# A change to a kernel

A Trainium2 kernel in Tile. Each change is traced through the code before it is run; then its result is given, and at the end why.

## The inputs

From the reference program:

~~~python
D_MODEL = 2048
BATCH = 1
SEQ = 256
DEPTH = 1
CHUNK = 64
Q_BLOCK = 128
D_CONV = D_MODEL // 2
D_ATTN = D_MODEL - D_CONV
N_HEADS = 8
HEAD_DIM = D_ATTN // N_HEADS // 2
V_DIM = 2 * HEAD_DIM
CONV_WIDTH = 31
N_GROUPS = 4
EXPERTS_PER_GROUP = 8
N_EXPERTS = N_GROUPS * EXPERTS_PER_GROUP
TOP_K = 2
D_EXPERT = 512
D_Q = N_HEADS * 2 * HEAD_DIM
D_V = N_HEADS * V_DIM
D_IN = 2 * D_CONV + 2 * D_Q + D_V
EPS = 1e-6
kernel_name = "hymba_conformer_diffattn_hiermoe_block"
_drawn_inputs = setup_inputs
def setup_inputs(seed: int = 0) -> dict:
    key = jax.random.key(seed)
    ks = jax.random.split(key, 24)
    nrm = lambda k, shape, s: jax.random.normal(k, shape, jnp.float32) * s
    L = DEPTH
    return {
        "x": nrm(ks[0], (BATCH, SEQ, D_MODEL), 1.0),
        "norm1_g": 1.0 + nrm(ks[1], (L, D_MODEL), 0.02),
        "w_in": nrm(ks[2], (L, D_MODEL, D_IN), D_MODEL ** -0.5),
        "conv_dw_kernel": nrm(ks[3], (L, CONV_WIDTH, D_CONV), CONV_WIDTH ** -0.5),
        "conv_dw_bias": nrm(ks[4], (L, D_CONV), 0.02),
        "conv_ln_g": 1.0 + nrm(ks[5], (L, D_CONV), 0.02),
        "conv_ln_b": nrm(ks[6], (L, D_CONV), 0.02),
        "q_norm_g": 1.0 + nrm(ks[7], (L, 2, HEAD_DIM), 0.02),
        "k_norm_g": 1.0 + nrm(ks[8], (L, 2, HEAD_DIM), 0.02),
        "lambda_q1": nrm(ks[9], (L, HEAD_DIM), 0.1),
        "lambda_k1": nrm(ks[10], (L, HEAD_DIM), 0.1),
        "lambda_q2": nrm(ks[11], (L, HEAD_DIM), 0.1),
        "lambda_k2": nrm(ks[12], (L, HEAD_DIM), 0.1),
        "subln_g": 1.0 + nrm(ks[13], (L, V_DIM), 0.02),
        "w_out": nrm(ks[14], (L, D_CONV + D_V, D_MODEL), (D_CONV + D_V) ** -0.5),
        "norm2_g": 1.0 + nrm(ks[15], (L, D_MODEL), 0.02),
        "w_group": nrm(ks[16], (L, D_MODEL, N_GROUPS), D_MODEL ** -0.5),
        "b_group": nrm(ks[17], (L, N_GROUPS), 0.01),
        "w_router": nrm(ks[18], (L, N_GROUPS, D_MODEL, EXPERTS_PER_GROUP), D_MODEL ** -0.5),
        "b_router": nrm(ks[19], (L, N_GROUPS, EXPERTS_PER_GROUP), 0.01),
        "w_gate": nrm(ks[20], (L, N_EXPERTS, D_MODEL, D_EXPERT), D_MODEL ** -0.5),
        "w_up": nrm(ks[21], (L, N_EXPERTS, D_MODEL, D_EXPERT), D_MODEL ** -0.5),
        "w_down": nrm(ks[22], (L, N_EXPERTS, D_EXPERT, D_MODEL), D_EXPERT ** -0.5),
    }
def setup_inputs(seed=0):
    import zlib
    import numpy as np
    out = dict(_drawn_inputs(seed))
    spreads = {}
    factors = {'conv_ln_g': 7.878,
     'lambda_q1': 2.862,
     'lambda_k1': 4.396,
     'b_group': 26.112,
     'b_router': 15.378,
     'conv_ln_b': 6.842,
     'q_norm_g': 5.19,
     'k_norm_g': 4.46,
     'lambda_k2': 3.823,
     'subln_g': 7.346,
     'norm2_g': 3.041}
    for name, (base, spread) in spreads.items():
        noise = np.random.default_rng([zlib.crc32(name.encode()), seed]).standard_normal(out[name].shape)
        drawn = base * np.exp(spread * noise) if base else spread * noise
        out[name] = __import__('jax').numpy.asarray(drawn.astype(out[name].dtype))
    for name, factor in factors.items():
        out[name] = (out[name] * factor).astype(out[name].dtype)
    return out
~~~

## The kernel

This version passes the check below. Parts that the changes do not touch are left out, as marked.

~~~python
import math
from contextlib import ExitStack
import concourse.bass as bass
import concourse.tile as tile
from concourse import mybir
from concourse.bass import ds
from concourse._compat import with_exitstack
F32 = mybir.dt.float32
F32R = mybir.dt.float32r
BF = mybir.dt.bfloat16
I32 = mybir.dt.int32
U32 = mybir.dt.uint32
AF = mybir.ActivationFunctionType
ALU = mybir.AluOpType
AX = mybir.AxisListType
EPS = 1e-6
S, D = 256, 2048
NT = 2
# ... lines 19 to 25 stand in the diff
D_IN = 5120
C = 64
# ... lines 28 to 41 stand in the diff
         ("lng", 8), ("lnb", 8), ("wr", KB * 36), ("ck", 8 * TAPS)]
OFF, _o = {}, 0
for _n, _w in _COLS:
    OFF[_n] = (_o, _o + _w)
    _o += _w
NPAR = _o
@with_exitstack
def block_kernel(ctx, tc, x, xT, par, w_in, w_out, w_gu, w_dn, out):
    nc = tc.nc
    cst = ctx.enter_context(tc.tile_pool(name="cst", bufs=1))
    wp = ctx.enter_context(tc.tile_pool(name="wp", bufs=1))
    def pair(i, shape, dt=F32):
        return wp.tile(shape, dt, name=f"v{i}")
    def unit(i, shape, dt=F32):
        return wp.tile(shape, dt, name=f"u{i}")
    def stream(i, src):
        t = pair(i, [128, 2, 2048])
        nc.sync.dma_start(t, src)
        return t
    front = ExitStack()
# ... lines 62 to 68 stand in the diff
        a, b = OFF[n]
        return pr[:, a:b]
    RING, XH, XL, CY, OT, QZ, HC, KV = (0, 1), 2, 3, 4, 5, 6, 7, 8
    SP = (18, 19, 20)
    IN_PAIRS = [RING[0], CY, OT] + [RING[i % 2] for i in range(17)]
    OUT_PAIRS = [RING[(17 + i) % 2] for i in range(8)]
    xT_s = pair(RING[1], [128, KB, S])
# ... lines 76 to 85 stand in the diff
    win += [stream(IN_PAIRS[2], w_in[2])]
    jp = wk.tile([128, 128], F32, name=f"t{NTMP - 1}", bufs=1)
    nc.gpsimd.iota(jp, pattern=[[1, 128]], base=0, channel_multiplier=-1,
                   allow_small_or_imprecise_dtypes=True)
    ident = cst.tile([128, 128], F32, name="ident")
    nc.vector.tensor_scalar(ident, jp, 0.0, None, op0=ALU.is_equal)
    before = cst.tile([128, 128], BF, name="before")
    nc.vector.tensor_scalar(before, jp, 0.0, None, op0=ALU.is_gt)
    ones_b = cst.tile([128, 128], BF, name="ones_b")
    nc.vector.memset(ones_b, 1.0)
    mean_w = cst.tile([128, 128], F32, name="mean_w")
    nc.vector.memset(mean_w, 1.0 / DC)
    slots = cst.tile([128, C], F32, name="slots")
    nc.gpsimd.iota(slots, pattern=[[1, C]], base=1, channel_multiplier=0,
                   allow_small_or_imprecise_dtypes=True)
# ... lines 101 to 112 stand in the diff
        i = free_banks.pop(0)
        return i, pbank.tile([128, 512], F32, name=f"b{i}")
    def tmp(shape=(128, 512)):
        i = free_tmps.pop(0)
        return i, wk.tile(list(shape), F32, name=f"t{i}", bufs=1)
    def newton(y, v, h, eng):
        eng.tensor_tensor(h, y, y, op=ALU.mult)
        if eng is nc.gpsimd:
            eng.tensor_tensor(h, h, v, op=ALU.mult)
            eng.tensor_scalar(h, h, -0.5, 1.5, op0=ALU.mult, op1=ALU.add)
            eng.tensor_tensor(y, h, y, op=ALU.mult)
        else:
            eng.scalar_tensor_tensor(h, h, -0.5, v, op0=ALU.mult, op1=ALU.mult)
            eng.scalar_tensor_tensor(y, h, 1.5, y, op0=ALU.add, op1=ALU.mult)
    def rstd_act(ssq, n, tiles):
        v, y, h = tiles
        nc.vector.tensor_scalar(v, ssq, 1.0 / n, EPS, op0=ALU.mult, op1=ALU.add)
        nc.scalar.activation(h, ssq, AF.Sqrt, bias=eps_c, scale=1.0 / n)
# ... lines 131 to 133 left out
    def rstd_bits(ssq, n, y, name, eng):
        shape = [128, ssq.shape[1]]
        v, h = sm.tile(shape, F32, name=name + "v"), sm.tile(shape, F32, name=name + "h")
        i = sm.tile(shape, I32, name=name + "i")
        eng.tensor_scalar(v, ssq, 1.0 / n, EPS, op0=ALU.mult, op1=ALU.add)
        nc.vector.tensor_scalar(i, v.bitcast(I32), 1, None, op0=ALU.logical_shift_right)
        nc.vector.tensor_scalar(y.bitcast(I32), i, -1.0, float(0x5F3759DF), op0=ALU.mult, op1=ALU.add)
        for _ in range(3):
# ... lines 142 to 144 left out
    room = {"A": 0.0, "D": 0.0, "P": 0.0}
    now = 0
    def forward(u, kind):
        u["ready"], u["at"] = None, 0
        while True:
            try:
                u["n"] = next(u["g"])
            except StopIteration:
                u["end"] = True
                units.remove(u)
                return
            if u["n"][0] == "W":
                u["at"] = now + u["n"][1]
            elif u["n"][0] == "C":
# ... lines 159 to 161 left out
        if kind and kind != u["n"][0] and not (u["n"][0] == "P" and u["quick"]):
            u["at"] = max(u["at"], now + 1)
    def start(gen, prio, ready=None, quick=False):
        u = {"g": gen, "p": prio, "end": False, "quick": quick}
        units.append(u)
        units.sort(key=lambda x: x["p"])
        forward(u, None)
        u["ready"] = ready
        return u
    def may(u, kind):
        return (not u["end"] and u["n"][0] == kind and u["at"] <= now
                and (u["ready"] is None or u["ready"]()))
    def fill(spare):
        while taps and spare > 0:
            spare -= TAP
            room["D"] -= TAP
            taps.pop(0)()
    def vector_phase(a, d):
        room["A"] = min(room["A"], SAVE) + a + room["P"]
        room["D"] = min(room["D"], SAVE) + d + room["P"]
        room["P"] = 0.0
        fill(room["D"] - sum(u["n"][1] for u in units if may(u, "D")))
        for kind in "AD":
            for u in list(units):
                while may(u, kind) and len(free_tmps) >= u["n"][2] and room[kind] > -0.3:
                    room[kind] -= u["n"][1]
                    forward(u, kind)
        fill(room["D"])
    def tensor_phase(keep):
        for u in list(units):
# ... lines 192 to 202 stand in the diff
        k = 0
        while not done():
            vector_phase(IDLE, IDLE)
            keep_warm(IDLE_MM)
            tensor_phase(0)
            now += 1
            k += 1
            assert k < 1000, [(u["p"], u["n"]) for u in units]
    xh, xl = [pair(i, [128, KB, S], F32R) for i in (XH, XL)]
    def split_x(kb):
        g = pr[:, kb:kb + 1]
        nc.scalar.activation(xh[:, kb], xT_s[:, kb], AF.Copy, scale=g)
        nc.vector.scalar_tensor_tensor(xl[:, kb], xT_s[:, kb], g, xh[:, kb].bitcast(F32),
                                       op0=ALU.mult, op1=ALU.subtract)
    rstd1 = cst.tile([128, NT], F32, name="rstd1")
    nlam = cst.tile([128, 1], F32, name="nlam")
    qg = cst.tile([128, 2], F32, name="qg")
    def norm1():
        ssq1 = sm.tile([128, NT], F32, name="ssq1")
        yield "A", 1.9, 0
        junk = pair(KV, [128, 2, D])
        nc.scalar.activation(junk[:, 0], xs[:, 0], AF.Square, accum_out=ssq1[:, 0:1])
        nc.vector.scalar_tensor_tensor(junk[:, 1], xs[:, 1], 1.0, xs[:, 1], op0=ALU.mult,
                                       op1=ALU.mult, accum_out=ssq1[:, 1:2])
        yield "D", 2.4, 0
        rstd_bits(ssq1, D, rstd1, "n", nc.vector)
    def scalars():
        yield "D", 1.0, 1
        lam = P("lam").rearrange("p (a d) -> p a d", a=4)
        i, ljunk = tmp((128, HD))
# ... lines 233 to 236 left out
        free_tmps.append(i)
        lexp = sm.tile([128, 2], F32, name="lexp")
        nc.scalar.activation(lexp, ldot, AF.Exp)
        nc.vector.tensor_tensor(nlam, lexp[:, 1:2], lexp[:, 0:1], op=ALU.subtract)
        nc.vector.tensor_scalar(nlam, nlam, LAM_INIT, None, op0=ALU.subtract)
# ... lines 242 to 291 left out
    cy, ot, acts = {}, {}, {}
    def conv_norm():
# ... lines 294 to 318 left out
        ts = [tmp((128, S)) for _ in range(3)]
# ... lines 320 to 323 left out
        nc.vector.tensor_scalar(v, var[:, :S], EPS, None, op0=ALU.add)
# ... lines 325 to 327 left out
        free_tmps.append(ts[0][0])
        free_tmps.append(ts[2][0])
        cy2 = pair(CY, [128, 2, 8, S], F32R)
        cy["h"], cy["l"] = cy2[:, 0], cy2[:, 1]
        for g in range(4):
            acts["cy", g] = start(conv_out(g, cr), 0)
    def conv_out(g, cr):
        c2, gs = cacc[:, 2 * g:2 * g + 2], slice(2 * g, 2 * g + 2)
        yield "D", 0.6, 0
        nc.vector.tensor_tensor(c2, c2, cr[:, None].to_broadcast([128, 2, S]), op=ALU.mult)
        yield "A", 1.2, 0
# ... lines 339 to 341 left out
        nc.scalar.activation(cy["h"][:, gs], c2, AF.Copy)
        yield "D", 0.6, 0
        nc.vector.tensor_tensor(cy["l"][:, gs], c2, cy["h"][:, gs].bitcast(F32), op=ALU.subtract)
    esum = cst.tile([128, NT, 2, NH], F32, name="esum")
    rq = cst.tile([128, 2, NT, 4, 2], F32, name="rqs")
    def turn(y, ys):
        b0, tp = bank()
        for b in range(4):
            nc.tensor.transpose(tp[:, b * 128:(b + 1) * 128], y[:, b * 128:(b + 1) * 128], ident)
        free_tmps.append(ys)
        return b0, tp.rearrange("p (b t) -> p b t", b=4)
    def squares(ps, ssq, scale):
        i, sq = tmp()
        w = 512 // ssq.shape[1]
        for j in range(ssq.shape[1]):
            c = slice(j * w, (j + 1) * w)
            nc.scalar.activation(sq[:, c], ps[:, c], AF.Square, scale=scale(j), accum_out=ssq[:, j:j + 1])
        free_tmps.append(i)
    def queries(half, ps):
        ssq = sm.tile([128, NT * 8], F32, name="qs")
        hs = slice(4 * half, 4 * half + 4)
        ys = []
        for t in range(NT):
            yield "A", 2.9, 2
            i, y = tmp()
            nc.scalar.activation(y, ps[t][1], AF.Copy, scale=rstd1[:, t:t + 1])
            squares(ps[t][1], ssq[:, 8 * t:8 * t + 8], lambda j: rstd1[:, t:t + 1])
            free_banks.append(ps[t][0])
            if t == 1:
                rstd_bits(ssq, HD, rq[:, half].rearrange("p t h r -> p (t h r)"), "k", nc.gpsimd)
            yield "P", 1, 0.44
            b0, tv = turn(y, i)
            yield "A", 1.1, 0
            for r in range(2):
                p = slice(64 * r, 64 * r + 64)
                nc.scalar.activation(qz[r][p, hs, t * 128:(t + 1) * 128], tv[p], AF.Copy, scale=qg[p, 0:1])
            free_banks.append(b0)
    def keys(half, ps):
        ssq = sm.tile([128, NT * 8], F32, name="qs")
        hs = slice(4 * half, 4 * half + 4)
        for t in range(NT):
            yield "A", 2.3, 1
            squares(ps[t][1], ssq[:, 8 * t:8 * t + 8], lambda j: rstd1[:, t:t + 1])
        rk = rstd_bits(ssq, HD, sm.tile([128, NT * 8], F32, name="rk"), "k", nc.gpsimd)
        yield "W", 2
        ys = []
        for t in range(NT):
            yield "D", 0.65, 1
            ys.append(tmp())
            nc.vector.scalar_tensor_tensor(ys[t][1].rearrange("p (h d) -> p h d", d=HD),
                                           ps[t][1].rearrange("p (h d) -> p h d", d=HD), rstd1[:, t:t + 1],
                                           rk[:, 8 * t:8 * t + 8, None].to_broadcast([128, 8, HD]),
# ... lines 394 to 399 stand in the diff
        for t in range(NT):
            yield "A", 0.6, 0
            nc.scalar.activation(kT[:, hs, t * 128:(t + 1) * 128], tvs[t][1], AF.Copy, scale=P("kg"))
            free_banks.append(tvs[t][0])
    def values(half, ps):
        for t in range(NT):
            yield "A", 0.6, 0
            nc.scalar.activation(vt[:, t, half * 512:(half + 1) * 512], ps[t][1], AF.Copy,
                                 scale=rstd1[:, t:t + 1])
            free_banks.append(ps[t][0])
    def attend(t, g, s, st):
# ... lines 411 to 424 left out
        for r in range(2):
            yield "D", 1.0, 0
            b0, v = pv[r]
            nc.vector.memset(v[0:64, :, K - 64:K], NEG)
            nc.vector.tensor_reduce(nm[:, r, 0, :nh], v, axis=AX.X, op=ALU.max, negate=True)
# ... lines 430 to 432 left out
        for r in range(2):
            yield "A", 0.25 * nh + 0.6, 2 - r
            b0, v = pv[r]
            i, p = tmp()
# ... lines 437 to 443 left out
        yield "D", 1.4, 0
        (i0, p0), (i1, p1) = pe
# ... lines 446 to 449 left out
        for j in range(nh):
            nc.vector.scalar_tensor_tensor(p0[:, j], p1[:, j], c[:, 1, j:j + 1], p0[:, j],
                                           op0=ALU.mult, op1=ALU.add)
        free_tmps.append(i1)
        if s == t:
            st["rs0"] = sm.tile([128, 4], F32, name="rs0", bufs=4)
            nc.vector.reciprocal(st["rs0"], esum[:, t, 0, 4 * g:4 * g + 4])
# ... lines 457 to 459 left out
        for j in range(nh):
            for kt in range(nk):
                nc.tensor.transpose(tv[:, j, kt], p0[:, j, kt * 128:(kt + 1) * 128], ident)
        free_tmps.append(i0)
        yield "A", 0.6, 1
        i, at = tmp()
        nc.scalar.activation(at, tp, AF.Copy)
        free_banks.append(b0)
        av = at.rearrange("p (h k q) -> p h k q", k=nk, q=128)
        yield "P", int("po" not in st), 0.9
        if "po" not in st:
            st["po"] = bank()
        for j in range(nh):
            h = h0 + j
            o = st["po"][1][:, (s * nh + j) * 128:(s * nh + j + 1) * 128]
            for kt in range(nk):
                nc.tensor.matmul(o, av[:, j, kt], vt[:, kt, h * VD:(h + 1) * VD],
                                 start=kt == 0, stop=kt == nk - 1)
        free_tmps.append(i)
    def attend_norm(t, g, st):
        yield "A", 1.4, 1
        b0, po = st["po"]
        if not ot:
            ot2 = pair(OT, [128, 2, NH, S], F32R)
            ot["h"], ot["l"] = ot2[:, 0], ot2[:, 1]
        ssq = sm.tile([128, 4], F32, name="os")
        rs0 = st["rs0"]
        squares(po, ssq, lambda j: rs0[:, j:j + 1])
        ro = rstd_bits(ssq, VD, sm.tile([128, 4], F32, name="oy"), "o", nc.gpsimd)
        yield "W", 2
        yield "D", 0.8, 1
        nc.vector.tensor_tensor(ro, ro, rs0, op=ALU.mult)
        i, ob = tmp()
        nc.vector.tensor_tensor(ob.rearrange("p (h d) -> p h d", h=4), po.rearrange("p (h d) -> p h d", h=4),
                                ro[:, :, None].to_broadcast([128, 4, VD]), op=ALU.mult)
        free_banks.append(b0)
        yield "P", 1, 0.44
        b0, tv = turn(ob, i)
        hs, ts = slice(4 * g, 4 * g + 4), slice(t * 128, (t + 1) * 128)
        yield "A", 0.6, 0
        nc.scalar.activation(ot["h"][:, hs, ts], tv, AF.Copy, scale=qg[:, 1:2])
        yield "D", 0.65, 0
        nc.vector.scalar_tensor_tensor(ot["l"][:, hs, ts], tv, qg[:, 1:2], ot["h"][:, hs, ts].bitcast(F32),
                                       op0=ALU.mult, op1=ALU.subtract)
        free_banks.append(b0)
    ssq2 = cst.tile([128, NT, 4], F32, name="ssq2")
# ... lines 506 to 513 left out
    def square_h(n, t):
        yield "AD"[t], 0.65, 1
        hv, ssq = xs[:, t, n * 512:(n + 1) * 512], ssq2[:, t, n:n + 1]
# ... lines 517 to 522 left out
    def finish(n, t, ps):
        yield "D", 0.65, 0
        hv = xs[:, t, n * 512:(n + 1) * 512]
        nc.vector.tensor_tensor(hv, hv, ps[1], op=ALU.add)
        free_banks.append(ps[0])
        start(square_h(n, t), 0)
        yield "P", 1, 0.44
        b0, tp = bank()
        for b in range(4):
            nc.tensor.transpose(tp[:, b * 128:(b + 1) * 128], hv[:, b * 128:(b + 1) * 128], ident)
        yield "A", 0.6, 1
        i, hT = tmp((128, 4, 128))
        nc.scalar.activation(hT, tp.rearrange("p (b t) -> p b t", b=4), AF.Copy)
        free_banks.append(b0)
        yield "P", 0, 0.87
        for k4 in range(4):
            kb = 4 * n + k4
            nc.tensor.matmul(rl[t][:, :128], hT[:, k4], pr[:, wr0 + 36 * kb:wr0 + 36 * kb + 128],
                             start=kb == 0, stop=kb == KB - 1)
        free_tmps.append(i)
    steps = []
    for n in range(10):
        for c in range(4):
            for k in range(2):
                steps.append((("in", 4 * n + c), (xh, xl), 4 * c + 2 * k, k, ("in", n),
                              c == 0 and k == 0, c == 3 and k == 1))
    at = 0
    for i, part in enumerate(PARTS):
        nck = 2 if part == "c" else 1
        for n in range(4):
            for c in range(nck):
                for k in range(2):
                    steps.append((("out", at), part, (4 if part == 1 else 0) + 4 * c + 2 * k, k, ("out", i, n),
                                  c == 0 and k == 0, c == nck - 1 and k == 1))
                at += 1
    wts = {("in", 2 * i + k): w[:, k] for i, w in enumerate(win) for k in range(2)}
    streams = [("in", i, IN_PAIRS[i], w_in[i]) for i in range(3, 20)]
    streams += [("out", i, OUT_PAIRS[i], w_out[i]) for i in range(8)]
    last_user = {i: -9 for i in SP}
    halves = {}
# ... lines 563 to 578 stand in the diff
            t = stream(u, src)
            wts[name, 2 * i], wts[name, 2 * i + 1] = t[:, 0], t[:, 1]
    done = {}
    def evacuated(name):
        return name in done and done[name]["end"]
    ps = {}
# ... lines 585 to 590 stand in the diff
                need = [("cy", kb0 // 2)] if lhs == "c" else [("n", t, lhs) for t in range(NT)]
                idle_until(lambda: all(u in acts and acts[u]["end"] for u in need))
                if pk[1] == 2 and not rl:
                    if len(free_banks) < 5:
                        idle_until(lambda: len(free_banks) >= 5)
                    rl = [bank()[1] for _ in range(NT)]
                lhs = (cy["h"], cy["l"]) if lhs == "c" else (ot["h"], ot["l"])
            if j == 0:
                split(0)
                split(1)
            ahead = 2 if j + 2 < 96 else 1
            while nsplit < min(j + ahead, len(steps) - 1):
                nsplit += 1
                if nsplit > 1:
                    split(nsplit)
            if j == SC_AT:
                acts["sc"] = start(scalars(), 0)
            if j == NORM1_AT:
                acts["n1"] = start(norm1(), 0)
            vector_phase(PACE_A, PACE_V)
            if first:
# ... lines 612 to 625 stand in the diff
                continue
            if pk[0] == "in":
                kind, half = ORDER[pk[1]]
                gen = {"c": gated, "q": queries, "k": keys, "v": values}[kind](half, ps[pk])
                acts[kind, half] = start(gen, 1, lambda: "n1" in acts and acts["n1"]["end"] and acts["sc"]["end"])
                if kind == "v":
                    g = half
                    for t in range(NT):
                        st = {}
                        subs = [start(attend(t, g, s, st), 2 + g, lambda g=g: all(
                            acts[x, g]["end"] for x in "qkv") and len(free_tmps) >= 3) for s in range(t + 1)]
                        acts["n", t, g] = start(attend_norm(t, g, st), 2 + g,
                                                lambda subs=subs: all(u["end"] for u in subs))
            elif pk[1] < 2:
# ... lines 640 to 646 stand in the diff
    def small(n, name, dt=F32):
        return cst.tile([128, NT, n], dt, name=name)
    def bc(v, n):
        return v.to_broadcast([128, NT, n])
    sst = cst.tile([128, NT], F32, name="sst")
    nc.vector.tensor_reduce(sst, ssq2, axis=AX.X, op=ALU.add)
    rstd2 = rstd_act(sst, D, [cst.tile([128, NT], F32, name="r2" + x) for x in "vyh"])
    lg = small(36, "lg")
    for t in range(NT):
        nc.vector.scalar_tensor_tensor(lg[:, t], rl[t][:, :36], rstd2[:, t:t + 1], P("rb"),
                                       op0=ALU.mult, op1=ALU.add)
    gl = lg[:, :, 0:NG]
    gm, geq, gf, goh = small(1, "gm"), small(NG, "geq"), small(1, "gf"), small(NG, "goh")
    nc.vector.tensor_reduce(gm, gl, axis=AX.X, op=ALU.max)
    nc.vector.tensor_tensor(geq, gl, bc(gm, NG), op=ALU.is_equal)
# ... lines 662 to 683 stand in the diff
    nc.tensor.matmul(cnt[:, NE:2 * NE], before, A[:, 1], start=False, stop=True)
    nc.tensor.matmul(cnt[:, 2 * NE:3 * NE], ones_b, A[:, 0], start=True, stop=False)
    nc.tensor.matmul(cnt[:, 2 * NE:3 * NE], ones_b, A[:, 1], start=False, stop=True)
    keep_warm(WARM2)
# ... lines 688 to 694 stand in the diff
        cmax = cst.tile([128, 1], F32, name="cmax")
        nc.vector.tensor_reduce(cmax, cnt[:, 2 * NE:3 * NE], axis=AX.X, op=ALU.max)
        nc.vector.tensor_copy(cmaxi, cmax)
        gd, ge, gs, gw = small(NG, "gd"), small(NG, "ge"), small(1, "gs"), small(1, "gw")
        nc.vector.tensor_tensor(gd, gl, bc(gm, NG), op=ALU.subtract)
        nc.scalar.activation(ge, gd, AF.Exp)
        nc.vector.tensor_reduce(gs, ge, axis=AX.X, op=ALU.add)
        nc.vector.reciprocal(gw, gs)
        dm, ex, e1, r1, w1, w2 = (small(1, "dm"), small(1, "ex"), small(1, "e1"), small(1, "r1"),
                                  small(1, "w1"), small(1, "w2"))
        nc.vector.tensor_tensor(dm, top[:, :, 1:2], top[:, :, 0:1], op=ALU.subtract)
        nc.scalar.activation(ex, dm, AF.Exp)
        nc.vector.tensor_scalar(e1, ex, 1.0, None, op0=ALU.add)
# ... lines 708 to 721 stand in the diff
    uses = {"tp": rest[:2], "gu": rest[2:4], "dn": rest[4:]}
    def ps_of(use):
        uses[use].append(uses[use].pop(0))
        return pbank.tile([128, 512], F32, name=f"b{uses[use][-1]}")
    ek = ctx.enter_context(tc.tile_pool(name="ek", bufs=1))
# ... lines 727 to 735 stand in the diff
        for t in range(NT):
            nc.tensor.matmul(ps[:, 0:4], dg[:, t].rearrange("p i c -> p (i c)"), wc(t), start=t == 0, stop=t == 1)
        sv = ek.tile([128, 2], F32, name="sv", bufs=3)
        for i in range(2):
            h = slice(64 * i, 64 * i + 64)
            nc.vector.tensor_copy(sv[h], ps[h, 2 * i:2 * i + 2])
        return sv
    def gather(dg, tT, k0, n):
        tp = ps_of("tp")
        tv = tp[:, :n * 128].rearrange("p (k c) -> p k c", k=n)
        for k in range(n):
            for t in range(NT):
                nc.tensor.matmul(tv[:, k], xs[:, t, (k0 + k) * 128:(k0 + k + 1) * 128],
                                 dg[:, t].rearrange("p i c -> p (i c)"), start=t == 0, stop=t == 1)
        nc.vector.tensor_tensor(tT[:, k0:k0 + n], tv,
                                g2v[:, k0:k0 + n, None].to_broadcast([128, n, 2 * C]), op=ALU.mult)
    hy = None
    ny = 0
    def gate_up(tT, chunk, sv, after_chunk=None):
        hid = ek.tile([128, DE], F32, name="hid")
        gu = [ps_of("gu") for _ in range(2)]
        for c in range(8):
            for i in range(2):
                w = chunk(i, c).rearrange("p (k g f) -> p k g f", g=2, k=2)
                for k2 in range(2):
                    kb = 2 * c + k2
                    for g in range(2):
                        h = 64 * (g ^ i)
                        nc.tensor.matmul(gu[i][h:h + 64], tT[:, kb, i * C:(i + 1) * C], w[:, k2, g],
                                         start=kb == 0, stop=kb == KB - 1, skip_group_check=True)
            if after_chunk is not None:
# ... lines 767 to 769 left out
        for i in range(2):
            own, other = slice(64 * i, 64 * i + 64), slice(64 - 64 * i, 128 - 64 * i)
# ... lines 772 to 782 left out
    def flip_weights(dg):
        td = ps_of("tp")
        for t in range(NT):
            nc.tensor.transpose(td[:, t * 128:(t + 1) * 128], dg[:, t].rearrange("p i c -> p (i c)"), ident)
        dwT = ek.tile([128, NT, 128], F32R, name="dwT", bufs=2)
        nc.scalar.activation(dwT, td[:, :256].rearrange("p (t q) -> p t q", t=NT), AF.Copy)
# ... lines 789 to 791 left out
    def down(hT, wd, between=None):
        ps = ps_of("dn")
        for f in range(4):
# ... lines 795 to 798 left out
            if between is not None:
                between(f)
        return ps
    def two_parts(y, ps, sv, a, b):
        nc.scalar.activation(y[:, 0, a:b], ps[:, :b - a], AF.Copy, scale=sv[:, 0:1])
        nc.vector.scalar_tensor_tensor(y[:, 1, a:b], ps[:, :b - a], sv[:, 0:1], y[:, 0, a:b].bitcast(F32),
                                       op0=ALU.mult, op1=ALU.subtract)
    def weigh(ps, sv):
        nonlocal hy, ny
        if hy is None:
# ... lines 809 to 813 left out
    def scatter(y, dwT, base, n, a=0, b=512, use="gu"):
        ns = slice(n * 512 + a, n * 512 + b)
        for t in range(NT):
            ps = ps_of(use)
            for k in range(2):
                nc.tensor.matmul(ps[:, :b - a], dwT[:, t], y[:, k, a:b], start=k == 0, stop=k == 1)
# ... lines 820 to 826 stand in the diff
    def next_pair():
        nonlocal ne
        i = E_RING[ne % len(E_RING)]
        ne += 1
        if i not in cells:
            cells[i] = pair(i, [128, 2, 2048])
        return cells[i]
    def source(x):
        kind, p, j = x
        return w_dn[p, j] if kind == "dn" else w_gu[p, j]
    def load(x):
        kind, p, j = x
        halves = len(E_RING) <= ne < len(E_RING) + HALVES or x == ("gu", NP - 1, 7)
        t = next_pair()
        for i in range(2):
            chunks[2 * p + i, j + 8 * (kind == "dn")] = t[:, i]
            if halves:
                nc.sync.dma_start(t[:, i], source(x)[:, i])
# ... lines 845 to 851 stand in the diff
    late = todo.pop(11)
    for n, x in enumerate(todo[:len(E_RING)]):
        if n == 7:
            for i, u in enumerate((18, 20)):
                chunks[i, 11] = unit(u, [128, 2048])
                nc.sync.dma_start(chunks[i, 11], source(late)[:, i])
        load(x)
    todo = todo[len(E_RING):]
    def load_next(*_):
        if len(todo) > 1:
            load(todo.pop(0))
        elif todo:
# ... lines 864 to 869 left out
    def store(n, a=0, b=512):
        ns = slice(n * 512 + a, n * 512 + b)
        for t in range(NT):
            (nc.sync, nc.scalar)[t].dma_start(ov[t][:, ns], acc[t][:, ns])
    def new_tT():
        return unit(19, [128, KB, 2 * C])
# ... lines 876 to 893 left out
    base = [xs[:, t] for t in range(NT)]
    for p in range(NP):
        last = p == NP - 1
# ... lines 897 to 910 left out
        if p > 0:
            base = acc
# ... lines 913 to 929 left out
        ps = ps_of("dn")
# ... lines 931 to 945 left out
    with tc.If(n_max > C):
        pe_ = cst.tile([128, 2, NT], F32, name="pe_")
        we_ = cst.tile([128, NT, 2, 2], F32, name="we_")
        posv = pos.rearrange("p t (q i) -> p t q i", i=2)
        WRv = WR.rearrange("p t (q i) c -> p t q i c", i=2)
        with tc.For_i(0, NP, 1) as q:
            for j in range(2):
                for i in range(2):
                    nc.vector.tensor_copy(we_[:, :, i], WRv[:, :, ds(q, 1), j].rearrange("p t o c -> p t (o c)"))
# ... lines 955 to 961 stand in the diff
                        gather(dg, tT, 4 * g, 4)
                    gu = []
                    for c in range(4):
                        w = pair(E_RING[c], [128, 2, 2048])
                        for k in range(2):
                            nc.sync.dma_start(w[:, k], w_gu[ds(q, 1), 2 * c + k, :, j].rearrange("o p c -> (o p) c"))
                            gu.append(w[:, k])
                    ts = [stream(E_RING[4 + n], w_dn[ds(q, 1), n].rearrange("o p k c -> (o p) k c"))
                          for n in range(4)]
                    dwT = flip_weights(dg)
                    hid = gate_up(tT, lambda i, c: gu[c], lambda: sv)
                    hT = flip_hidden(hid)
                    for n in range(4):
                        scatter(weigh(down(hT, [ts[n][:, j]] * 2), sv), dwT, acc, n)
                    nc.vector.tensor_scalar(pe_, pe_, 2.0 * C, None, op0=ALU.subtract)
        for t in range(NT):
            nc.sync.dma_start(ov[t], acc[t])
def layout(x, norm1_g, w_in, conv_dw_kernel, conv_dw_bias, conv_ln_g, conv_ln_b,
# ... lines 980 to 983 left out
    x = np.asarray(x).reshape(S, D)
    def blk(v):
        return np.asarray(v).reshape(-1, 128).T
    def rep(v):
        v = np.asarray(v).reshape(1, -1)
        return np.repeat(v, 128, axis=0)
    wr = np.concatenate([np.asarray(w_group)[0],
                         np.asarray(w_router)[0].transpose(1, 0, 2).reshape(D, NE)], axis=1)
    parts = {
# ... lines 993 to 997 left out
        "lam": np.concatenate([rep(lambda_q1), rep(lambda_k1), rep(lambda_q2), rep(lambda_k2)], axis=1),
        "rb": np.concatenate([rep(b_group), rep(b_router)], axis=1),
        "wr": wr.reshape(KB, 128, 36).transpose(1, 0, 2).reshape(128, -1),
    }
    par = np.concatenate([parts[n] for n, _ in _COLS], axis=1)
    xT = x.T.reshape(KB, 128, S).transpose(1, 0, 2).reshape(128, KB * S)
    col = np.arange(D_IN).reshape(-1, 256)
    first = {"q": 8, "k": 12, "v": 16}
# ... lines 1006 to 1022 left out
def kernel(**inputs):
# ... lines 1024 to 1027 left out
    for name, a in zip(_INS, layout(**inputs)):
        arrays[f"in_{name}_dram"] = a
        args.append(nc.dram_tensor(f"in_{name}_dram", a.shape, mybir.dt.from_np(a.dtype),
                                   kind="ExternalInput").ap())
# ... lines 1032 to 1036 left out
~~~

## The check

Each version is built for the chip and then run in the instruction-level simulator with its race detector on. The run must end, and the outputs must be finite and agree with the reference within bounds. A version can fail by a data race, a semaphore race, a deadlock, NaN or inf, wrong values, a read of memory that it has not written, or a refusal by the build. The simulator fills memory that was never written with NaN and refuses most reads of bytes that still belong to an earlier tile. Tile gives a tile its slot at its first write; tiles of one tag take their slots in the order in which the code first writes them, while other ready work may be reordered; a deadlock over slots is found when the kernel is built. The race detector takes semaphore waits and drains, with what follows from them, as order. Queue order serves between TensorE's matmuls and transposes, except in the row-tile case below; on another engine it does not order a compute instruction's write after an earlier compute instruction's read, whatever the distance. It also counts as data races, when nothing orders them, two engines on one PSUM bank and 32-partition quadrant, reads included; two matmuls from different row tiles of one tiling mode into one bank and quadrant; and two Pool instructions in which different Q7 cores both read or both write the same 16 partitions, the cores being counted from each operand's start partition. A wait on an engine's compute instruction covers its earlier compute instructions. Most reads of SBUF or PSUM bytes last written under another tensor's name are refused, padding included.

## Change 1, to the kernel above

~~~diff
--- before.py
+++ after.py
@@ -19,7 +19,7 @@
 KB = D // 128
 DC = 1024
 TAPS = 31
-ORDER = [('c', 0), ('c', 1), ('c', 2), ('k', 0), ('k', 1), ('q', 0), ('c', 3), ('v', 0), ('q', 1), ('v', 1)]
+ORDER = [('c', 0), ('c', 1), ('c', 2), ('k', 0), ('k', 1), ('q', 0), ('v', 0), ('c', 3), ('q', 1), ('v', 1)]
 NH, HD, VD = 8, 64, 128
 NE, NG, EPG = 32, 4, 8
 DE = 512
@@ -28,14 +28,14 @@
 LAM_INIT = 0.8 - 0.6 * math.exp(-0.3 * 0)
 NEG = -1.0e30
 PACE_A, PACE_V = 1.3, 1.25
-PARTS = (0, 1, "c")
+PARTS = (0, "c", 1)
 TAP = 0.38
 IDLE = 2.5
 SC_AT = 4
 PIECES = ((0, 256), (256, 384), (384, 512))
 HALVES = 4
 IDLE_MM = 2
-WARM, WARM2 = 12, 3
+WARM0, WARM, WARM2 = 11, 12, 3
 SAVE, NTMP, NORM1_AT = 0.0, 6, 5
 MANUAL = {mybir.EngineType.PE, mybir.EngineType.Activation, mybir.EngineType.DVE, mybir.EngineType.Pool}
 _COLS = [("g1", 16), ("g2", 16), ("lam", 4 * HD), ("qg", 1), ("kg", 1), ("sg", 1), ("rb", 36), ("cb", 8),
@@ -62,7 +62,6 @@
     pr = front.enter_context(tc.tile_pool(name="prm", bufs=1)).tile([128, NPAR], F32, name="pr")
     p1 = OFF["g2"][1]
     nc.scalar.dma_start(pr[:, :p1], par[:, :p1])
-    nc.scalar.dma_start(pr[:, p1:], par[:, p1:])
     wk = front.enter_context(tc.tile_pool(name="wk", bufs=2))
     sm = front.enter_context(tc.tile_pool(name="sm", bufs=2))
     def P(n):
@@ -76,10 +75,15 @@
     xTv = xT.rearrange("p (k t) -> p k t", k=KB)
     win = [pair(IN_PAIRS[i], [128, 2, 2048]) for i in range(2)]
     for q in range(4):
-        nc.sync.dma_start(xT_s[:, 4 * q:4 * q + 4], xTv[:, 4 * q:4 * q + 4])
         for p in range(2):
             cs = slice(p * 1024, (p + 1) * 1024)
+            if q == 0:
+                nc.sync.dma_start(xT_s[:, 2 * p:2 * p + 2], xTv[:, 2 * p:2 * p + 2])
+            elif p == 0:
+                nc.sync.dma_start(xT_s[:, 4 * q:4 * q + 4], xTv[:, 4 * q:4 * q + 4])
             nc.sync.dma_start(win[q // 2][:, q % 2, cs], w_in[q // 2][:, q % 2, cs])
+        if q == 1:
+            nc.sync.dma_start(pr[:, p1:], par[:, p1:])
     xs = cst.tile([128, NT, D], F32, name="xs")
     for t in range(NT):
         nc.sync.dma_start(xs[:, t], x[t * 128:(t + 1) * 128])
@@ -101,12 +105,13 @@
     back = cst.tile([128, NT, EPG], F32, name="back")
     nc.gpsimd.iota(back, pattern=[[0, NT], [1, EPG]], base=-EPG, channel_multiplier=0,
                    allow_small_or_imprecise_dtypes=True)
-    place = cst.tile([128, NT, EPG], U32, name="place")
-    nc.gpsimd.iota(place, pattern=[[0, NT], [1, EPG]], base=0, channel_multiplier=0)
+    place = cst.tile([128, NT, NE], U32, name="place")
+    nc.gpsimd.iota(place, pattern=[[0, NT], [1, NE]], base=0, channel_multiplier=0)
     dummy = cst.tile([128, 1], F32, name="dummy")
     g2v = cst.tile([128, KB], F32, name="g2v")
     eps_c = cst.tile([128, 1], F32, name="eps_c")
     nc.vector.memset(eps_c, EPS)
+    nc.scalar.activation(dummy, eps_c, AF.Copy)
     pbank = ctx.enter_context(tc.tile_pool(name="pbank", bufs=1, space=bass.MemoryType.PSUM))
     free_banks, free_tmps = list(range(8)), list(range(NTMP))
     def bank():
@@ -192,11 +197,12 @@
             while may(u, "P") and len(free_banks) - u["n"][1] >= keep:
                 room["P"] += u["n"][2]
                 forward(u, "P")
-    def keep_warm(n):
+    def keep_warm(n, w=None):
         if n and free_banks:
             i, ps = bank()
             for _ in range(n):
-                nc.tensor.matmul(ps[:, :128], ident, ident, start=True, stop=True)
+                w = ident if w is None else w
+                nc.tensor.matmul(ps[:, :128], w, w, start=True, stop=True)
             free_banks.append(i)
     def idle_until(done):
         nonlocal now
@@ -394,6 +400,7 @@
                                            op0=ALU.mult, op1=ALU.mult)
             free_banks.append(ps[t][0])
         tvs = []
+        yield "W", 1
         for t in range(NT):
             yield "P", 1, 0.44
             tvs.append(turn(ys[t][1], ys[t][0]))
@@ -563,16 +570,23 @@
     nsplit = 0
     def split(j):
         key, lhs, _, k, _, _, _ = steps[j]
-        if key[0] == "in" and key[1] < 4:
-            for kb in range(4 * key[1] + 2 * k, 4 * key[1] + 2 * k + 2):
+        kx = range(4 * key[1] + 2 * k, 4 * key[1] + 2 * k + 2) if key[0] == "in" and key[1] < 4 else ()
+        if j > 0:
+            for kb in kx:
                 split_x(kb)
         i = min(SP if j < 96 else SP[1:], key=lambda x: last_user[x])
         assert last_user[i] < now
         last_user[i] = j
         sp = unit(i, [128, 2, 2, 512], F32R)
         w = wts[key].rearrange("p (k c) -> p k c", k=4)[:, 2 * k:2 * k + 2]
-        nc.scalar.activation(sp[:, 0], w, AF.Copy)
-        nc.vector.tensor_tensor(sp[:, 1], w, sp[:, 0].bitcast(F32), op=ALU.subtract)
+        if j == 0:
+            for k2, kb in enumerate(kx):
+                split_x(kb)
+                nc.scalar.activation(sp[:, 0, k2], w[:, k2], AF.Copy)
+                nc.vector.tensor_tensor(sp[:, 1, k2], w[:, k2], sp[:, 0, k2].bitcast(F32), op=ALU.subtract)
+        else:
+            nc.scalar.activation(sp[:, 0], w, AF.Copy)
+            nc.vector.tensor_tensor(sp[:, 1], w, sp[:, 0].bitcast(F32), op=ALU.subtract)
         halves[j] = sp
         if k == 1 and key[1] % 2 and streams:
             name, i, u, src = streams.pop(0)
@@ -585,6 +599,7 @@
     acts["cn"] = start(conv_norm(), 0, lambda: conv_left[0] < 31)
     manual = ExitStack()
     manual.enter_context(tc.manual_schedule(engines=MANUAL))
+    keep_warm(WARM0, mean_w)
     if True:
         for j, (key, lhs, kb0, k, pk, first, last) in enumerate(steps):
             if key[0] == "out":
@@ -612,14 +627,36 @@
                 if len(free_banks) < 2:
                     idle_until(lambda: len(free_banks) >= 2)
                 ps[pk] = [bank() for _ in range(NT)]
-            for k2 in range(2):
-                for t in range(NT):
-                    ts = slice(t * 128, (t + 1) * 128)
-                    o, sp = ps[pk][t][1], halves[j]
-                    lh, ll = lhs[0][:, kb0 + k2, ts], lhs[1][:, kb0 + k2, ts]
-                    nc.tensor.matmul(o, lh, sp[:, 0, k2], start=first and k2 == 0, stop=False)
-                    nc.tensor.matmul(o, lh, sp[:, 1, k2], start=False, stop=False)
-                    nc.tensor.matmul(o, ll, sp[:, 0, k2], start=False, stop=last and k2 == 1)
+            def products(j, tiles):
+                _, _, kb0, _, pk, first, last = steps[j]
+                for k2 in range(2):
+                    for t in tiles:
+                        ts = slice(t * 128, (t + 1) * 128)
+                        o, sp = ps[pk][t][1], halves[j]
+                        lh, ll = lhs[0][:, kb0 + k2, ts], lhs[1][:, kb0 + k2, ts]
+                        nc.tensor.matmul(o, lh, sp[:, 0, k2], start=first and k2 == 0, stop=False)
+                        nc.tensor.matmul(o, lh, sp[:, 1, k2], start=False, stop=False)
+                        nc.tensor.matmul(o, ll, sp[:, 0, k2], start=False, stop=last and k2 == 1)
+            if j >= len(steps) - 2:
+                if j == len(steps) - 2:
+                    split(j + 1)
+                    nsplit = j + 1
+                    products(j, [0])
+                    products(j + 1, [0])
+                    tensor_phase(2)
+                    now += 1
+                    start(finish(pk[2], 0, ps[pk][0]), 1, quick=True)
+                else:
+                    products(j - 1, [1])
+                    tensor_phase(0)
+                    now += 1
+                    vector_phase(PACE_A, PACE_V)
+                    products(j, [1])
+                    tensor_phase(0)
+                    now += 1
+                    start(finish(pk[2], 1, ps[pk][1]), 1, quick=True)
+                continue
+            products(j, range(NT))
             tensor_phase(2)
             now += 1
             if not last:
@@ -640,7 +677,7 @@
                 start(add_part(pk[2], ps[pk]), 1)
             else:
                 for t in range(NT):
-                    start(finish(pk[2], t, ps[pk][t]), 1, quick=True)
+                    start(finish(pk[2], t, ps[pk][t]), 1, quick=pk[2] == 3)
         nc.scalar.activation(dummy, eps_c, AF.Sqrt)
         idle_until(lambda: not units)
     keep_warm(WARM)
@@ -662,22 +699,18 @@
     nc.vector.tensor_tensor(geq, geq, back[:, :, :NG], op=ALU.mult)
     nc.vector.tensor_reduce(gf, geq, axis=AX.X, op=ALU.min)
     nc.vector.tensor_tensor(goh, back[:, :, :NG], bc(gf, NG), op=ALU.is_equal)
-    pick = cst.tile([128, NT, NG, EPG], F32, name="pick")
-    goh4 = goh[:, :, :, None].to_broadcast([128, NT, NG, EPG])
-    nc.vector.tensor_tensor(pick, lg[:, :, NG:].rearrange("p t (g e) -> p t g e", g=NG), goh4, op=ALU.mult)
-    el, top, idx = small(EPG, "el"), small(8, "top"), small(8, "idx", U32)
-    nc.vector.tensor_reduce(el, pick.rearrange("p t g e -> p t e g"), axis=AX.X, op=ALU.add)
+    el, top, idx = small(NE, "el"), small(8, "top"), small(8, "idx", U32)
+    nc.vector.tensor_scalar(goh, goh, -1.0, -NEG, op0=ALU.add, op1=ALU.mult)
+    nc.vector.tensor_tensor(el.rearrange("p t (g e) -> p t g e", g=NG), lg[:, :, NG:].rearrange("p t (g e) -> p t g e", g=NG),
+                            goh[:, :, :, None].to_broadcast([128, NT, NG, EPG]), op=ALU.add)
     for t in range(NT):
         nc.vector.max(top[:, t], el[:, t])
     for t in range(NT):
         nc.vector.max_index(idx[:, t], top[:, t], el[:, t])
-    oh1, oh2, a8 = small(EPG, "oh1"), small(EPG, "oh2"), small(EPG, "a8")
-    nc.vector.tensor_tensor(oh1, place, bc(idx[:, :, 0:1], EPG), op=ALU.is_equal)
-    nc.vector.tensor_tensor(oh2, place, bc(idx[:, :, 1:2], EPG), op=ALU.is_equal)
-    nc.vector.tensor_tensor(a8, oh1, oh2, op=ALU.add)
-    A = small(NE, "A", BF)
-    nc.vector.tensor_tensor(A.rearrange("p t (g e) -> p t g e", g=NG), goh4,
-                            a8[:, :, None, :].to_broadcast([128, NT, NG, EPG]), op=ALU.mult)
+    oh1, oh2, A = small(NE, "oh1"), small(NE, "oh2"), small(NE, "A", BF)
+    nc.vector.tensor_tensor(oh1, place, bc(idx[:, :, 0:1], NE), op=ALU.is_equal)
+    nc.vector.tensor_tensor(oh2, place, bc(idx[:, :, 1:2], NE), op=ALU.is_equal)
+    nc.vector.tensor_tensor(A, oh1, oh2, op=ALU.add)
     cnt = bank()[1]
     nc.tensor.matmul(cnt[:, 0:NE], before, A[:, 0], start=True, stop=True)
     nc.tensor.matmul(cnt[:, NE:2 * NE], ones_b, A[:, 0], start=True, stop=False)
@@ -688,7 +721,6 @@
     pos = small(NE, "pos")
     nc.vector.scalar_tensor_tensor(pos, cnt[:, :2 * NE].rearrange("p (t e) -> p t e", t=NT), 1.0, A,
                                    op0=ALU.add, op1=ALU.mult)
-    W = small(NE, "W")
     WR = cst.tile([128, NT, NE, 2], F32, name="WR")
     cmaxi = cst.tile([128, 1], I32, name="cmaxi")
     def combine_weights():
@@ -708,14 +740,11 @@
         nc.vector.reciprocal(r1, e1)
         nc.vector.tensor_tensor(w1, r1, gw, op=ALU.mult)
         nc.vector.tensor_tensor(w2, w1, ex, op=ALU.mult)
-        c8, d8 = small(EPG, "c8"), small(EPG, "d8")
-        nc.vector.tensor_tensor(c8, oh1, bc(w1, EPG), op=ALU.mult)
-        nc.vector.tensor_tensor(d8, oh2, bc(w2, EPG), op=ALU.mult)
-        nc.vector.tensor_tensor(c8, c8, d8, op=ALU.add)
-        nc.vector.tensor_tensor(W.rearrange("p t (g e) -> p t g e", g=NG), goh4,
-                                c8[:, :, None, :].to_broadcast([128, NT, NG, EPG]), op=ALU.mult)
+        nc.vector.tensor_tensor(oh1, oh1, bc(w1, NE), op=ALU.mult)
+        nc.vector.tensor_tensor(oh2, oh2, bc(w2, NE), op=ALU.mult)
+        nc.vector.tensor_tensor(oh1, oh1, oh2, op=ALU.add)
         r2 = rstd2[:, :, None].to_broadcast([128, NT, NE])
-        nc.vector.tensor_tensor(WR[:, :, :, 0], W, r2, op=ALU.mult)
+        nc.vector.tensor_tensor(WR[:, :, :, 0], oh1, r2, op=ALU.mult)
         nc.vector.tensor_copy(WR[:, :, :, 1], r2)
     front.close()
     rest = free_banks + [i for i in range(8) if i not in free_banks]
@@ -727,9 +756,8 @@
     acc = None
     def dispatch(pc):
         dg = ek.tile([128, NT, 2, C], F32, name="dg", bufs=2)
-        for t in range(NT):
-            for i in range(2):
-                nc.vector.tensor_scalar(dg[:, t, i], slots, pc(t, i), None, op0=ALU.is_equal)
+        nc.vector.tensor_tensor(dg, slots[:, None, None, :].to_broadcast([128, NT, 2, C]),
+                                pc[:, :, :, None].to_broadcast([128, NT, 2, C]), op=ALU.is_equal)
         return dg
     def slot_scalars(dg, wc):
         ps = ps_of("tp")
@@ -820,7 +848,7 @@
             nc.vector.tensor_tensor(acc[t][:, ns], base[t][:, ns], ps[:, :b - a], op=ALU.add)
     ov = out.rearrange("(t p) d -> t p d", p=128)
     NP = NE // 2
-    E_RING = [XH, XL, QZ, KV, HC, OT, RING[1], CY, RING[0]]
+    E_RING = [XH, XL, HC, QZ, KV, CY, RING[1], OT, RING[0]]
     chunks = {}
     ne = 0
     cells = {}
@@ -845,7 +873,7 @@
         if not halves:
             nc.sync.dma_start(t, source(x))
     def dispatch_pair(p):
-        return dispatch(lambda t, i: pos[:, t, 2 * p + i:2 * p + i + 1])
+        return dispatch(pos[:, :, 2 * p:2 * p + 2])
     def pair_scalars(dg, p):
         return slot_scalars(dg, lambda t: WR[:, t, 2 * p:2 * p + 2].rearrange("p e c -> p (e c)"))
     todo = [x for p in range(NP) for x in [("gu", p, j) for j in range(8)] + [("dn", p, n) for n in range(4)]]
@@ -955,7 +983,7 @@
                     nc.vector.tensor_scalar(pe_[:, i], posv[:, :, ds(q, 1), j].rearrange("p t o -> p (t o)"),
                                             float((i + 1) * C), None, op0=ALU.subtract)
                 with tc.For_i(0, (S - C + 2 * C - 1) // (2 * C), 1) as s:
-                    dg = dispatch(lambda t, i: pe_[:, i, t:t + 1])
+                    dg = dispatch(pe_.rearrange("p i t -> p t i"))
                     sv = slot_scalars(dg, lambda t: we_[:, t].rearrange("p i c -> p (i c)"))
                     tT = new_tT()
                     for g in range(4):
~~~

### Trace

1. The diff, hunk by hunk.
- ORDER swaps `('c', 3)` and `('v', 0)`. PARTS becomes `(0, "c", 1)`. WARM0 = 11 is new.
- The second parameter DMA into `pr[:, p1:]` moves to the sync queue. `xT_s` quarter 0 is loaded in two halves.
- `place` widens to NE columns. A `Copy` activation of `eps_c` into `dummy` is added.
- `keep_warm` takes an operand. `keys` yields one more "W".
- `split(0)` is done block by block.
- `keep_warm(WARM0, mean_w)` runs at the head of the manual schedule.
- The matmuls move into `products`, and the last two steps get their own order, with a `split(j + 1)`.
- `finish` takes `quick=pk[2] == 3`.
- The router uses 32-wide masks (el, oh1, oh2, A), and W, pick and a8 go.
- `dispatch` becomes one broadcast compare. E_RING is permuted.

2. ORDER and PARTS. The out steps follow PARTS: part 0 gives 4 x 1 x 2 = 8 steps (80 to 87), "c" gives 4 x 2 x 2 = 16 (88 to 103), and part 1 gives 8 (104 to 111), so there are 112 steps. The expression `(4 if part == 1 else 0)` still picks heads 4 to 7. Index 2 is now part 1, and `if pk[1] == 2 and not rl` fires at step 104. The host packing that must follow the same order is in left-out lines and is not judged.

3. Loads. Does every part of `xT_s`, `win` and `pr` still get written? For q = 0, p = 0 and 1 write blocks 0:2 and 2:4; for q = 1 to 3, blocks 4q to 4q+4. `win[q // 2][:, q % 2, cs]` is unchanged. `pr[:, p1:]` is written at q = 1, once. All are tracked tile writes.

4. Small additions. `nc.scalar.activation(dummy, eps_c, AF.Copy)` follows `nc.vector.memset(eps_c, EPS)`, so its input is written. `keep_warm(WARM0, mean_w)` reads a tile that `nc.vector.memset(mean_w, 1.0 / DC)` fills, and its product goes to a bank that is then freed. A 128 x 128 fp32 pair matches the previous ident case.

5. `split(0)`. kx = range(0, 2), so k2 = 0 and 1 write `sp[:, 0, k2]` and `sp[:, 1, k2]`. That covers all of [128, 2, 2, 512]. For j > 0, `split_x` runs first as before.

6. The last two steps. How far has `nsplit` advanced when j = 110? The unchanged loop is `while nsplit < min(j + ahead, len(steps) - 1)`, with `ahead = 2 if j + 2 < 96 else 1`.
- j = 0: the bound is 2; nsplit passes 1 without a call (already split) and calls split(2).
- j = 93: the bound is 95, so nsplit = 95. j = 94: ahead = 1 and the bound is 95, so nothing. j = 95: split(96).
- j = 109: the bound is min(110, 111) = 110, so split(110).
- j = 110: the bound is min(111, 111) = 111, so split(111) is called here, before `vector_phase`.

Then the new branch, `if j == len(steps) - 2: split(j + 1)`, calls split(111) a second time in the same step.

7. Which slots does the second call take? For j >= 96 only `SP[1:]`, that is u19 and u20, are used. Before step 110's loop the two slots hold 109 (call it Y) and 110 (call it X). The first split(111) takes the minimum, 109, so Y gets 111. The second sees 111 and 110 and takes X, which holds the halves of step 110. At that point `products(110, ...)` has not been issued at all.

8. Does the assertion stop it? It demands `last_user[i] < now`, so 110 < now. `now += 1` ran once for each of steps 0 to 109, giving 110, plus one for each turn of `idle_until`. With no idle turn at all the assertion would raise during the build. Idle turns are likely: step 88 must wait for the convolution's output, whose taps at 0.38 each compete with attention for a vector allowance of 1.25 a step. The tap count is partly in left-out lines, so this is an estimate. With one idle turn the check passes and the second split proceeds.

9. What then happens on X? `unit(19 or 20, ...)` comes from `wp` with bufs=1, so the new tile needs the slot of the old one. Its first write, `nc.scalar.activation(sp[:, 0], w, AF.Copy)`, must wait until every accessor of the old tile is finished. `halves[111]` now names the new tile, while `halves[110]` still names the old one.

10. The TensorE order, fixed by `manual_schedule` with PE in MANUAL:
- j = 110: `products(j, [0])` reads the old X for tile 0.
- j = 110: `products(j + 1, [0])` reads `halves[111]`, the new X.
- j = 111: `products(j - 1, [1])` reads the old X again, for tile 1.

So products(111, [0]) waits for the ScalarE and VectorE writes of the new X. Those wait for the release of the old X, which needs products(110, [1]). That stands behind products(111, [0]) in the TensorE order. The Trainium skill states that matmuls start and complete in program order; only weight loads are pulled ahead, so nothing breaks the circle.

11. Could the circle open otherwise? Had only the first split(111) existed, it would have used Y, whose readers at step 109 precede it, and the order of tile 0 before tile 1 would be harmless. The redundant call alone moves 111 onto X. The stream pop inside it is harmless: 25 streams against 28 odd-chunk calls, so the list is already empty.

12. The router. `goh` becomes (goh - 1) * 1e30, so 0 for the chosen group and -1e30 elsewhere, and adding it leaves the eight chosen logits exact. The top two lie in that group, and `idx` is a global expert index that `place` of width 32 matches. A is written before oh1 is reused. W's reader now takes `oh1`. The values hold.

13. `dispatch`. `slots[:, None, None, :]` and `pc[:, :, :, None]` both reach [128, NT, 2, C]. `pos[:, :, 2p:2p+2]` is (t, i), and `pe_` is rearranged from (i, t) to (t, i), so both callers agree.

14. E_RING holds the same nine indices in another order, with OT later because part 1 now ends the projection. Each pair's first write still waits for its earlier tenant.

15. Weighing. The repeated split(111) is certain from the printed loop bounds. It leads to a slot cycle between ScalarE/VectorE and TensorE, which the build should find as a deadlock. The lesser alternative is the kernel's own assertion, if no idle turn occurred. No other hunk shows an earlier fault. The forecast is a deadlock.

Verdict before the run: it deadlocks (chance of passing: 4 in 100).

### Result

The version deadlocked.

~~~text
DeadlockException: Deadlock detected!
Tile v5_3215 (needed by I-3216, InstDMACopy from kernel.py::874) is waiting for a slot of tag 'v5' (without tag= or offset=, a tile's tag is its name) of pool 'wp' (bufs=1); all of that tag's slots are held by v5_1692.
Tile v0_3217 (needed by I-3218, InstDMACopy from kernel.py::874) is waiting for a slot of tag 'v0' (without tag= or offset=, a tile's tag is its name) of pool 'wp' (bufs=1); all of that tag's slots are held by v0_2782.
Tile u19_3030 (needed by I-3031, InstActivation from kernel.py::588) is waiting for a slot of tag 'u19' (without tag= or offset=, a tile's tag is its name) of pool 'wp' (bufs=1); all of that tag's slots are held by u19_2982.
If the tiles on a line above must be live at the same time, raise bufs= for their tag or give some of them another tag.
  line 1061, in kernel: with tile.TileContext(nc) as tc:
~~~

## Trying a fix

Trace steps 6 to 10 found this. `u19_3030`, needed by the activation at line 588, is the repeated split(111); `u19_2982` holds step 110's halves. The `v5` and `v0` waits are downstream. The loop already supplies split(111), so the explicit call must go.

~~~diff
--- before.py
+++ after.py
@@ -640,6 +640,4 @@
             if j >= len(steps) - 2:
                 if j == len(steps) - 2:
-                    split(j + 1)
-                    nsplit = j + 1
                     products(j, [0])
                     products(j + 1, [0])
~~~

One split(111) remains, on the slot of step 109, whose readers are already issued; `halves[110]` keeps its slot for both tiles, so the circle opens. Dropping `nsplit = j + 1` changes nothing, since the loop leaves 111. The main risk is hidden: `finish(3, 0)` is quick and `finish(2, t)` is not, so its router products may come first and close the sum early. Left-out lines and host packing add some doubt. Chance of passing: 77 in 100.

The patched version stopped with an error in the simulator.

~~~text
RuntimeError: I-3099: start=False matmul into b0_2875 outside an open accumulation group in that PSUM bank (none started, already stopped, or the data belongs to another group): missing start=True?
~~~

### A second try, on top of the first

The deadlock is gone, and a fault that it hid shows. I-3099 adds with start=False in `b0_2875`, likely `rl[0]`'s bank, outside an open group. Call step 110's time N. `finish(2, 0)` is not quick: vector add at N, transposes at N+1, copy at N+2, router matmuls at N+3. `finish(3, 0)`, started after step 110, is quick: add and transposes at N+1, copy and matmuls at N+2. Its kb 15 closes the sum before kb 8 to 11 arrive. The change set this off with `quick=pk[2] == 3`: the last two steps leave by `continue`, so this branch sees only n below 3 and the flag is always false. All tiles need one pace; quick for the earlier ones keeps the tail's pace.

~~~diff
--- before.py
+++ after.py
@@ -676,5 +676,5 @@
             else:
                 for t in range(NT):
-                    start(finish(pk[2], t, ps[pk][t]), 1, quick=pk[2] == 3)
+                    start(finish(pk[2], t, ps[pk][t]), 1, quick=True)
         nc.scalar.activation(dummy, eps_c, AF.Sqrt)
         idle_until(lambda: not units)
~~~

With `quick=True`, `finish(2, 0)` adds and transposes at N, copies and multiplies at N+1, one step ahead of `finish(3, 0)`. Equal priority and pace keep list order when room or banks run short. The earlier transposes need banks, but `tensor_phase(2)` keeps two back, and attention has ended by then. The first version ran all of these quick. What remains is a fault in the router, dispatch or left-out lines that neither stop let the run reach. Chance of passing: 85 in 100.

The patched version passed the check.

The run confirms the equal pace and, with the values, the hunks together; it proves no hunk alone, and the patched version was not run on a chip. The patch cures the second fault for the check and gives up the slower pace of blocks 0 to 2. "All tiles need one pace" is too strong: each tile's router sum has to take block 0 first and block 3 last. Naming `rl[0]` was an inference.

## Why change 1 failed

A tile whose tag has one slot gets it only when the old tile's last reader is done, so in a fixed TensorE order that reader may not stand behind a reader of the new tile. The skill page on TensorE has matmuls complete in program order. Before the change the loop alone split step 111, onto the slot of step 109.

The second fault has another rule: the simulator takes a matmul with `start=False` and without `skip_group_check=True` only inside a group that `start=True` opened and `stop=True` has not closed. In `finish`, `start=kb == 0` and `stop=kb == KB - 1` tie the group to block order. Nothing but the start times, the list order and the pacing of the units keeps that order. Before the change each `finish` was quick, and the blocks came in turn. The skill page on PSUM says that the flag for the last matmul has no observable effect on hardware, so the late products would still be added there; the objection is the check's.

On a chip. The build stops while the instructions are being ordered, so no program exists and nothing reaches a chip.

The trace in hindsight. The forecast was right. Steps 6, 7 and 10 decided it: the double split(111), its move onto the slot of step 110, and the TensorE order. The trace left X unnamed; the rotation makes it u19, since from step 96 even steps use it. Step 8 rested on an estimate; the build got past `assert last_user[i] < now`, so at least one idle turn occurred. Step 2 left the host packing open, and the patched version's pass settles it for `(0, "c", 1)`. The trace listed `quick=pk[2] == 3` in step 1 and did not follow it; step 15's view that no other hunk shows an earlier fault still holds, as that fault lay behind the deadlock.

To carry over. When a change adds an explicit prefetch call to a loop that already prefetches, recount the loop's bound at that trip, and see which single-buffered slot a repeated call takes and which later instruction still reads its old tile. When it changes the pace of units that add into one accumulation group, check that the block with `start=True` still comes first and the block with `stop=True` still comes last.
